# A change to a kernel

A Trainium2 kernel in Tile. Each change is traced through the code before it is run; then its result is given, and at the end why.

## The inputs

From the reference program:

~~~python
D_MODEL = 1024
BATCH = 1
SEQ = 512
DEPTH = 1
DEC_BATCH = 8
DEC_SEQ = 1
PAST_LEN = 4096
PAGE_SIZE = 128
N_META = 16
CHUNK = 128
ML_HEADS = 4
ML_DK = D_MODEL // ML_HEADS
ML_DV = D_MODEL // ML_HEADS
RT_HEADS = 4
RT_DK = D_MODEL // RT_HEADS
RT_DV = D_MODEL // RT_HEADS
ML_W = ML_HEADS * ML_DV
RT_W = RT_HEADS * RT_DV
D_FF = ((-(-8 * D_MODEL // 3) + 255) // 256) * 256
ROPE_BASE = 10000.0
ALPHA = (2 * DEPTH) ** 0.25
BETA = (8 * DEPTH) ** -0.25
LN_EPS = 1e-5
SPLIT_SIZES = (ML_HEADS * ML_DK, ML_HEADS * ML_DK, ML_W, ML_W, ML_HEADS, ML_HEADS,
               RT_HEADS * RT_DK, RT_HEADS * RT_DK, RT_W, RT_W, D_MODEL, D_MODEL)
D_IN = sum(SPLIT_SIZES)
kernel_name = "mlstm_retention_gated_hybrid_step"
_first_inputs = setup_inputs
_narrow_inputs = setup_inputs
~~~

The reference program's inputs, by name, type and shape:

~~~text
x_prompt: float32 [1, 512, 1024]
x_sample: float32 [8, 1, 1024]
state_mlstm_C: float32 [1, 8, 4, 256, 256]
state_mlstm_n: float32 [1, 8, 4, 256]
state_mlstm_m: float32 [1, 8, 4]
state_ret_S: float32 [1, 8, 4, 256, 256]
meta_tokens: float32 [16, 1024]
w_in: float32 [1, 1024, 10248]
b_in: float32 [1, 10248]
ml_norm_g: float32 [1, 1024]
rt_norm_g: float32 [1, 1024]
w_out: float32 [1, 1024, 1024]
ln1_g: float32 [1, 1024]
ln1_b: float32 [1, 1024]
w_gate: float32 [1, 1024, 2816]
w_up: float32 [1, 1024, 2816]
w_down: float32 [1, 2816, 1024]
ln2_g: float32 [1, 1024]
ln2_b: float32 [1, 1024]
~~~

## The kernel

This version passes the check below. Parts that the changes do not touch are left out, as marked.

~~~python
from collections import defaultdict
from contextlib import ExitStack
import numpy as np
import concourse.bass as bass
import concourse.tile as tile
from concourse import mybir
F32 = mybir.dt.float32
F32R = mybir.dt.float32r
I32 = mybir.dt.int32
AF = mybir.ActivationFunctionType
ALU = mybir.AluOpType
AX = mybir.AxisListType
PSUM = bass.MemoryType.PSUM
DRAM = bass.MemoryType.DRAM
D = 1024
NM = 16
T = 528
NB = 8
NT = T + NB
NQ = NT - NM
H = 4
FF = 22
ALPHA = 2 ** 0.25
EPS = 1e-5
STILE = []
# ... lines 26 to 31 left out
SW = _off
MID = 256
MIDC = (slice(256, 512), slice(656, 912))
DT = MID + NM
SEC = {"mq": 0, "mk": 1, "mv": 2, "mo": 3, "rq": 4, "rk": 5, "rv": 6, "rg": 7, "ga": 8, "gb": 9}
STREAM = [("mv", 0), ("mv", 1), ("mk", 0), ("mk", 1), ("mq", 0), ("mq", 1),
          ("rv", 0), ("rv", 1), ("rk", 0), ("rk", 1), ("rq", 0), ("rq", 1),
          ("mo", 0), ("ga", 0), ("mo", 1), ("ga", 1), ("rg", 0), ("rg", 1), ("gb", 0), ("gb", 1)]
NS = len(STREAM)
WIDE = ("mk", "mv", "rk", "rv")
C_BIN = 0
C_GML = C_BIN + H * NS
C_GRT = C_GML + 8
C_LN = C_GRT + 8
C_RW = C_LN + 32
C_BG = C_RW + 20
C_RS = C_BG + 1
C_N = C_RS + 8
WARM = 7
class Step:
    def __init__(self, unit, ks, rhs, halves, first, last, evac):
        self.unit = unit
        self.ks = ks
        self.rhs = rhs
        self.halves = halves
        self.first = first
        self.last = last
        self.evac = evac
def body(nc, tc, a, o):
    ctx = ExitStack()
    V = nc.vector
    G = nc.gpsimd
    A = nc.scalar
    PE = nc.tensor
    SP = nc.sync
    const = ctx.enter_context(tc.tile_pool(name="const", bufs=1))
    wp = ctx.enter_context(tc.tile_pool(name="w", bufs=3))
    dram = ctx.enter_context(tc.tile_pool(name="dram", bufs=1, space=DRAM))
    pmain = ctx.enter_context(tc.tile_pool(name="pmain", bufs=2, space=PSUM))
    paux = ctx.enter_context(tc.tile_pool(name="paux", bufs=2, space=PSUM))
    ctx.enter_context(tc.manual_schedule())
    def act(out, in_, func=AF.Copy, **kw):
        A.activation(out, in_, func, **kw)
    def tt(out, x, y, op, eng=None):
        (eng or V).tensor_tensor(out, x, y, op=op)
    def stt(out, x, s, y, op0, op1, **kw):
        V.scalar_tensor_tensor(out, x, s, y, op0=op0, op1=op1, **kw)
    def ts(out, x, s1, op0, s2=None, op1=None):
        if op1 is None:
            V.tensor_scalar(out, x, s1, None, op0=op0)
        else:
            V.tensor_scalar(out, x, s1, s2, op0=op0, op1=op1)
    def split(h, l, x):
        act(h, x)
        tt(l, x, h.bitcast(F32), ALU.subtract)
    def split_g(h, l, x):
        act(h, x)
        yield
        tt(l, x, h.bitcast(F32), ALU.subtract)
    pending = []
    def start(g):
        if g is not None and next(g, 0) is None:
            pending.append(g)
    def tick():
        now = pending[:]
        pending.clear()
        for g in now:
            start(g)
    def drain():
        while pending:
            tick()
    def aux():
        return paux.tile([128, 512], F32, name="aux")
    def acc():
        return paux.tile([128, 512], F32, name="acc")
    cols = const.tile([128, C_N], F32, name="cols")
    ident = const.tile([128, 128], F32, name="ident")
    ones = const.tile([128, 128], F32, name="ones")
    onesR = const.tile([128, 2], F32R, name="onesR")
    V.memset(ones, 1.0)
    V.memset(onesR.bitcast(F32), 1.0)
    raw, wH, wL, extra = {}, {}, {}, {}
    NU = a["wall"].shape[0]
    state = {"loaded": 0, "split": 0}
    def load_units(upto):
        while state["loaded"] < min(upto, NU):
            u = state["loaded"]
            raw[u] = wp.tile([128, 1024], F32, name="raw")
            SP.dma_start(raw[u], a["wall"][u])
            state["loaded"] += 1
    def split_units(upto):
        while state["split"] < min(upto, NU):
            u = state["split"]
            if u in extra:
                h, l = extra[u]()
            else:
                h = wp.tile([128, 1024], F32R, name="wH")
                l = wp.tile([128, 1024], F32R, name="wL")
            start(split_g(h, l, raw.pop(u)))
            wH[u], wL[u] = h, l
            state["split"] += 1
    def mm3(out, lh, ll, rh, rl, start, stop):
        PE.matmul(out, ll, rh, start=start, stop=False)
        PE.matmul(out, lh, rl, start=False, stop=False)
        PE.matmul(out, lh, rh, start=False, stop=stop)
    drv = {"ps": None, "evac": None}
    def flush():
        if drv["evac"] is not None:
            e = drv["evac"]
            drv["evac"] = None
            start(e())
    def prep(u):
        split_units(u + 3)
        load_units(u + 6)
    def run_step(st, side=None):
        if st.first:
            tick()
            flush()
            drv["ps"] = pmain.tile([128, 2, 512], F32, name="pp")
        ps = drv["ps"]
        n = len(st.ks)
        for i, (k, wsl) in enumerate(st.ks):
            if i % 2 == 0:
                if i or not st.first:
                    tick()
                if side:
                    side(i // 2)
            if i == n // 2:
                prep(st.unit)
            rh, rl = st.rhs(k)
            h, l = wH[st.unit][:, wsl], wL[st.unit][:, wsl]
            for pi, (w, r) in enumerate(((l, rh), (h, rl), (h, rh))):
                for hi, (lo, wd) in enumerate(st.halves):
                    PE.matmul(ps[:, hi, :wd], w, r[:, lo:lo + wd],
                              start=(st.first and i == 0 and pi == 0),
                              stop=(st.last and i == n - 1 and pi == 2))
        if st.last:
            ev = st.evac
            drv["evac"] = lambda: ev(ps)
    def run_pair(ks, rhs, lo, n, evac, side=None):
        tick()
        flush()
        ps = pmain.tile([128, 2, 512], F32, name="pp")
        last = len(ks) - 1
        for i, (k, ws) in enumerate(ks):
# ... lines 177 to 187 left out
    def newton_start(pool, v, shape):
        ti = pool.tile(shape, I32, name="nti")
        r = pool.tile(shape, F32, name="nr")
        ts(ti, v.bitcast(I32), 1, ALU.arith_shift_right)
        ts(r.bitcast(I32), ti, -1.0, ALU.mult, 1597463007.0, ALU.add)
        return r, pool.tile(shape, F32, name="nt")
    def newton(pool, v, shape):
        r, t = newton_start(pool, v, shape)
        for _ in range(3):
            tt(t, r, r, ALU.mult)
            stt(t, t, -0.5, v, ALU.mult, ALU.mult)
            stt(r, t, 1.5, r, ALU.add, ALU.mult)
        return r
    def newton_g(pool, v, shape):
        r, t = newton_start(pool, v, shape)
        for i in range(3):
            if i:
                yield
            tt(t, r, r, ALU.mult, G)
            tt(t, t, v, ALU.mult, G)
            G.tensor_scalar(t, t, -0.5, 1.5, op0=ALU.mult, op1=ALU.add)
            tt(r, r, t, ALU.mult, G)
        return r
    kcols = [(k, slice(k * 128, (k + 1) * 128)) for k in range(8)]
    mgd = dram.tile([128, 2, 4, NQ], F32, name="mgd")
    right = tc.alloc_tile_pool(name="mg", bufs=1, side="right")
    mgH = right.tile([128, 4, NQ], F32R, name="mgH")
    mgL = right.tile([128, 4, NQ], F32R, name="mgL")
    keep = tc.alloc_tile_pool(name="keep", bufs=1, side="right")
    sm = tc.alloc_tile_pool(name="sm", bufs=2, side="right")
    pa = ExitStack()
    wk = pa.enter_context(tc.tile_pool(name="wk", bufs=1))
    xp = pa.enter_context(tc.tile_pool(name="x", bufs=1))
    rows_p = tc.alloc_tile_pool(name="rows", bufs=1, side="right")
    xH = xp.tile([128, 8, NT], F32R, name="xH")
    xL = xp.tile([128, 8, NT], F32R, name="xL")
    def wt(name, shape, bufs, dt=F32):
        return (keep if name in ("tmp", "sg") else wk).tile(shape, dt, name=name, bufs=bufs)
    cs = wk.tile([128, 2, NT], F32, name="cs")
    gc = wk.tile([128, 3, 5, H], F32, name="gc")
    dsc = keep.tile([128, 3, H, NB], F32, name="dsc")
    nst = keep.tile([128, H, 2, NB], F32, name="nst")
    pnout = keep.tile([128, H, 2], F32, name="pnout")
    kH = wk.tile([128, 2, T], F32R, name="kH")
    kL = wk.tile([128, 2, T], F32R, name="kL")
    qH = wk.tile([128, 2, 512], F32R, name="qH")
    qL = wk.tile([128, 2, 512], F32R, name="qL")
    vH = wk.tile([128, 4, 258], F32R, name="vH")
    vL = wk.tile([128, 4, 258], F32R, name="vL")
    sH = wk.tile([128, SW], F32R, name="sH")
    sL = wk.tile([128, SW], F32R, name="sL")
    sw = wk.tile([128, SW], F32, name="sw")
    natr = keep.tile([128, 4, 256], F32, name="natr")
    ST = ((0, 16), (32, 48), (64, 80))
    vst = wk.tile([80, 4, 258], F32R, name="vst")
    kst = wk.tile([80, 256], F32R, name="kst")
    tri = wk.tile([80, 4, 128], F32R, name="tri")
# ... lines 245 to 253 left out
    wg = rows_p.tile([128, 8, 8], F32, name="wg")
    wgs = rows_p.tile([128, 8, 72], F32R, name="wgs")
    G.memset(wgs.bitcast(F32), 0.0)
    min_ = rows_p.tile([4, NB], F32, name="min")
    xs = [wt("raw2", [128, 2, NT], 4) for _ in range(4)]
    for u in range(2):
        raw[u] = wp.tile([128, 1024], F32, name="raw")
        wH[u] = wp.tile([128, 1024], F32R, name="wH")
        wL[u] = wp.tile([128, 1024], F32R, name="wL")
    state["loaded"] = state["split"] = 2
    warm = const.tile([128, 4], F32, name="warm")
# ... lines 265 to 283 left out
    first_ps = [pmain.tile([128, 2, 512], F32, name="pp") for _ in range(2)]
    gps = [aux(), aux()]
    GT = [(j, min(128, NT - 128 * j)) for j in range(5)]
# ... lines 287 to 311 left out
    gd = dram.tile([H, T], F32, name="gd")
    dd = dram.tile([1, 3 * H * NB], F32, name="dd")
    gs = {}
    def gate_in():
        li = rows_p.tile([8, NT], F32, name="li")
# ... lines 317 to 324 left out
        ps = aux()
# ... lines 326 to 328 left out
        f = rows_p.tile([128, 5, 4], F32, name="gf")
# ... lines 330 to 333 left out
    def gate_logs():
        f = gs["f"]
        u, z, z2, p = (rows_p.tile([128, 5, 4], F32, name=n) for n in ("gu", "gz", "gz2", "gp"))
# ... lines 337 to 348 left out
    def gate_tr():
        f = gs["f"]
        lf = rows_p.tile([4, NT], F32, name="lf")
        tail = acc()
        ps = aux()
# ... lines 354 to 361 left out
    def gate_rows():
        li, f = gs["li"][0:4], gs["lf"]
        B, av, g, m, on, ws = (rows_p.tile([4, T], F32, name=n) for n in ("B", "av", "g", "m", "on", "ws"))
# ... lines 365 to 371 left out
        ngt = rows_p.tile([4, 1], F32, name="ngt")
        ts(ngt, g[:, T - 1:T], -1.0, ALU.mult)
        act(ws, av, AF.Exp, bias=ngt)
        ts(ws, ws, 1.0 / 16, ALU.mult)
        gs.update(av=av, ws=ws, g=g, B=B, m=m, en=on)
    def gate_rows2():
# ... lines 378 to 387 left out
        dr = rows_p.tile([4, 3, NB], F32, name="dr")
        mm = rows_p.tile([4, NB], F32, name="mm")
        mn = rows_p.tile([4, NB], F32, name="mn")
# ... lines 391 to 403 left out
        G.dma_start(dsc.rearrange("p s h b -> p (s h b)"), dd.to_broadcast([128, 3 * H * NB]))
    def gate_cols(which):
        ps = aux()
        for s in which:
            src = gs[("av", "ws", "en")[s]]
            for j in range(4 if s == 2 else 5):
                lo, n = (NM + 128 * j, 128) if s == 2 else (128 * j, STILE[j][0])
                c = (s * 5 + j) * 4
                PE.transpose(ps[:n, c:c + 4], src[:, lo:lo + n], ident[:4, :4])
        pv = ps[:, 0:60].rearrange("p (s j h) -> p s j h", s=3, j=5)
        for s in which:
            V.tensor_copy(gc[:, s, 0:4, :], pv[:, s, 0:4, :])
            if s < 2:
                V.tensor_copy(gc[0:16, s, 4, :], pv[0:16, s, 4, :])
    tiles = [dict() for _ in range(H)]
    late = {}
    def lt(name, shape, bufs, dt=F32):
        if "p" not in late:
            rows_p.release()
            late["p"] = tc.alloc_tile_pool(name="late", bufs=1, side="right")
        return late["p"].tile(shape, dt, name=name, bufs=bufs)
    def nat(br):
        if br == "r":
            return natr
        if "nat" not in late:
            late["nat"] = lt("natm", [128, 4, 256], 1)
        return late["nat"]
    sched = defaultdict(list)
    def at(h, t, fn):
        sched[h * NS * 4 + t].append(fn)
    def bcol(h, b):
        c = C_BIN + h * NS + b
        return cols[:, c:c + 1]
    def ev_raw(h, b, sec, dt):
        br = sec[0]
# ... lines 439 to 455 left out
    def dcols(h, sec, r):
        d = tiles[h]
        br = sec[0]
        if sec[1] == "v":
            d["dc" + br] = sm.tile([128, 3, 2, NB], F32, name="dc")
        V.tensor_copy(d["dc" + br][:, "qkv".index(sec[1])], r[:, :, T:])
# ... lines 462 to 482 left out
    def ev_gate(h, b, sec, dt):
        def go(ps):
            d = tiles[h]
            sg = wt("tmp", [128, NT], 3)[:, :NQ] if sec != "mo" else wt("sg", [128, NQ], 4)
            act(sg.rearrange("p (a b) -> p a b", a=2), ps[:, :, :260], AF.Sigmoid, bias=bcol(h, b))
            if sec == "mo":
# ... lines 489 to 493 left out
            elif sec == "rg":
                t = wt("sg", [128, NQ], 4)
                stt(t.rearrange("p (a b) -> p a b", a=2), ps[:, :, :260], bcol(h, b),
                    sg.rearrange("p (a b) -> p a b", a=2), ALU.add, ALU.mult)
# ... lines 498 to 501 left out
    def transposed(src, js):
        ps = aux()
        for i, j in enumerate(js):
            m = STILE[j][0]
            for dt in range(2):
                PE.transpose(ps[:m, i * 256 + dt * 128:i * 256 + dt * 128 + 128],
                             src[:, dt, 128 * j:128 * j + m], ident)
        return ps
    def v_tr(h, br, js):
        m = STILE[js[0]][0]
        ps = transposed(tiles[h][br + "v"], js)
        n = len(js)
        x = ps[:m, :256 * n].rearrange("p (a b) -> p a b", a=n)
        if js == (4,):
            act(vst[0:16, 3, 0:256], ps[:16, :256])
            yield
            tt(vst[64:80, 3, 0:256], ps[:16, :256], vst[0:16, 3, 0:256].bitcast(F32), ALU.subtract)
            G.dma_start(vst[32:48, :, 0:256], vst[0:16, :, 0:256])
            return
        c = slice(js[0], js[0] + n)
        act(vH[:m, c, 0:256], x)
        yield
        tt(vL[:m, c, 0:256], x, vH[:m, c, 0:256].bitcast(F32), ALU.subtract)
        lo = max(js[0], 1)
        for (p, q), src in ((ST[0], vH), (ST[2], vL)):
            G.dma_start(vst[p:q, lo - 1:c.stop - 1, 0:256], src[0:16, lo:c.stop, 0:256])
    def k_tr(h, br, js):
        d = tiles[h]
        m = STILE[js[0]][0]
        ps = transposed(d[br + "k"], js)
        def w(j):
            if br == "m":
                return gc[:m, 1, j, h:h + 1]
            c = C_RW + h * 5 + j
            return cols[:m, c:c + 1]
        if js == (4,):
            for p, q in (ST[0], ST[2]):
                act(kst[p:q], ps[:16, :256], AF.Copy, scale=w(4))
            yield
            stt(kst[32:48], ps[:16, :256], w(4), kst[0:16].bitcast(F32), ALU.mult, ALU.subtract)
            return
        kwH = wt("kwH", [128, 2, 256], 2, F32R)
        kwL = wt("kwL", [128, 2, 256], 2, F32R)
        for i, j in enumerate(js):
            d["kw", j] = (kwH[:, i], kwL[:, i])
            act(kwH[:m, i], ps[:m, i * 256:(i + 1) * 256], AF.Copy, scale=w(j))
        yield
        for i, j in enumerate(js):
            stt(kwL[:m, i], ps[:m, i * 256:(i + 1) * 256], w(j), kwH[:m, i].bitcast(F32), ALU.mult, ALU.subtract)
    def kv_mm(h, br, js):
        d = tiles[h]
        mid = br == "r" and js[0] == 2
        if js[0] == 0 or mid:
            d["acc"] = [acc(), acc()]
        for j in js:
            for dt in range(2):
                c = slice(dt * 128, (dt + 1) * 128)
                out = d["acc"][dt][:, :258]
                if j == 4:
                    PE.matmul(out, kst[:, c], vst[:, 3, :], start=False, stop=True)
                else:
                    kwH, kwL = d["kw", j]
                    mm3(out, kwH[:, c], kwL[:, c], vH[:, j, :], vL[:, j, :], j == 0 or mid and j == 2, br == "r" and j == 1)
    def kv_mid(h):
        for dt in range(2):
            act(sH[:, MIDC[dt]], tiles[h]["acc"][dt][:, :256])
        yield
        for dt in range(2):
            c = MIDC[dt]
            tt(sL[:, c], tiles[h]["acc"][dt][:, :256], sH[:, c].bitcast(F32), ALU.subtract)
    def kv_out(h, br):
        d = tiles[h]
        out = o["pC"] if br == "m" else o["pS"]
        for dt in range(2):
            t = wt("tmp", [128, NT], 3)[:, :256]
            ps = d["acc"][dt]
            if br == "r":
                tt(t, ps[:, 0:256], sH[:, MIDC[dt]].bitcast(F32), ALU.add)
                tt(t, t, sL[:, MIDC[dt]].bitcast(F32), ALU.add, G)
            else:
                act(t, ps[:, 0:256])
                act(pnout[:, h, dt:dt + 1], ps[:, 256:257])
            G.dma_start(out[h, dt * 128:(dt + 1) * 128, :], t)
    def gload(h):
        d = tiles[h]
        d["G"] = wt("GD", [128, 2 * DT], 1)[:, :512]
        SP.dma_start(d["G"], gd[h:h + 1, NM:].to_broadcast([128, 512]))
    def dload(h):
        d = tiles[h]
        d["D"] = wt("GD", [128, 2 * DT], 1)
        SP.dma_start(d["D"], a["dtab"][h])
    def w_make(h, j):
        m, oc, off = STILE[j]
        n = 512 - oc
        act(sw[:m, off:off + n], tiles[h]["G"][:m, oc:], AF.Exp, bias=gc[:m, 0, j, h:h + 1], scale=-1.0)
        w = sw[:m, off:off + (112 if j == 0 else m)]
        G.affine_select(out=w, in_=w, pattern=[[1, 112 if j == 0 else m]], compare_op=ALU.is_ge, fill=0.0,
                        base=NM if j == 0 else 0, channel_multiplier=-1)
    def scores(h, br, j):
        m, oc, off = STILE[j]
        n = (512 if br == "m" or j > 1 else MID) - oc
        ps = aux()
        for dt in range(2):
            c = slice(128 * j, 128 * j + m)
            mm3(ps[:m, :n], kH[:, dt, c], kL[:, dt, c], qH[:, dt, oc:oc + n], qL[:, dt, oc:oc + n], dt == 0, dt == 1)
        x = sw[:m, off:off + n]
        if br == "m":
# ... lines 609 to 628 left out
    def pv(h, br, i):
        d = tiles[h]
        if i == 0:
            d["sum"] = sm.tile([128, 4], F32, name="sum")
            d["den"] = sm.tile([128, 4], F32, name="den")
        ps = acc()
        n = 258 if br == "m" else 256
        mid = br == "r" and i > 1
        if mid:
            for dt in range(2):
                c = slice(128 * i, 128 * i + 128)
                mm3(ps[:, :n], qH[:, dt, c], qL[:, dt, c], sH[:, MIDC[dt]], sL[:, MIDC[dt]], dt == 0, False)
        for j in range(2 if mid else 0, i + 1):
            m, oc, off = STILE[j]
# ... lines 643 to 650 left out
    def head_norm(h, br):
        d = tiles[h]
        x = nat(br)
        mean, sq, e = d["sum"], sm.tile([128, 4], F32, name="sq"), d["den"]
        G.tensor_scalar(mean, mean, -1.0 / 256, None, op0=ALU.mult)
        if br == "m":
            tt(e, e, e, ALU.mult, G)
            G.tensor_scalar(e, e, EPS, None, op0=ALU.mult)
        yield
        for i in range(4):
# ... lines 661 to 676 left out
    def back(h, br, et):
        ps = aux()
        for i in range(4):
            PE.transpose(ps[:, 128 * i:128 * (i + 1)], tiles[h]["nat" + br][:, i, et * 128:(et + 1) * 128], ident)
        return ps
    def gcol(h, br, et):
        c = (C_GML if br == "m" else C_GRT) + 2 * h + et
        return cols[:, c:c + 1]
    def dec_rows(h, br):
        d = tiles[h]
        dc = d["dc" + br]
        ps = aux()
        PE.transpose(ps[:32, :128], dc[:, 0:2].rearrange("p s t b -> p (s t b)"), ident)
        t = wt("tmp", [128, NT], 3)[:32, :128]
        act(t, ps[:32, :128])
        kq = dram.tile([32, 128], F32, name="kq%d%s" % (h, br))
        d["kq" + br] = kq
        G.dma_start(kq, t)
        vs = sm.tile([128, 2, NB], F32, name="vs")
        if br == "m":
            tt(vs, dc[:, 2], dsc[:, 1, h:h + 1, :].to_broadcast([128, 2, NB]), ALU.mult, G)
        else:
            G.tensor_scalar(vs, dc[:, 2], 1.0 / 16, None, op0=ALU.mult)
        d["vs" + br] = vs
        d["y" + br] = sm.tile([128, 2, NB], F32, name="y")
    def dec_load(h, br, b):
        d = tiles[h]
        c = lt("dC", [128, 512], 3)
        SP.dma_start(c, a["sC" if br == "m" else "sS"][h, :, b, :])
        k = lt("dkq", [128, 512], 3)
        row = d["kq" + br].rearrange("(s b) c -> b s c", b=NB)[b:b + 1]
        SP.dma_start(k.rearrange("p (s c) -> p s c", s=4), row.broadcast_to([128, 4, 128]))
        d["dC" + br, b] = (c, k)
    def dec_unit(h, br, b):
# ... lines 711 to 717 left out
        stt(c, c, w, t.rearrange("p a b -> p (a b)"), ALU.mult, ALU.add)
        G.dma_start(o["dC" if br == "m" else "dS"][h, :, b, :], c)
        for et in range(2):
            stt(t[:, et, :], c[:, et * 256:(et + 1) * 256], 1.0, k[:, 0:256], ALU.mult, ALU.mult,
                accum_out=d["y" + br][:, et, b:b + 1])
    def dec_stat1(h, br):
        d = tiles[h]
        y = d["y" + br]
        pk = sm.tile([128, 2, NB], F32, name="pk")
        tt(pk[:, 0], y[:, 0], y[:, 1], ALU.add, G)
        if br == "m":
            dc = d["dcm"]
            n1 = sm.tile([128, 2, NB], F32, name="n1")
            wc = dsc[:, 0, h:h + 1, :].to_broadcast([128, 2, NB])
            ws = dsc[:, 1, h:h + 1, :].to_broadcast([128, 2, NB])
            tt(n1, dc[:, 1], ws, ALU.mult, G)
            tt(nst[:, h], nst[:, h], wc, ALU.mult, G)
            tt(nst[:, h], nst[:, h], n1, ALU.add, G)
            tt(n1, nst[:, h], dc[:, 0], ALU.mult, G)
            tt(pk[:, 1], n1[:, 0], n1[:, 1], ALU.add, G)
        d["pk" + br] = pk
    def dec_stat2(h, br):
        d = tiles[h]
        y, pk = d["y" + br], d["pk" + br]
        w = 2 * NB if br == "m" else NB
        ps = aux()
        PE.matmul(ps[:, :w], ones, pk.rearrange("p a b -> p (a b)")[:, :w], start=True, stop=True)
        yc = sm.tile([128, 2, NB], F32, name="yc")
        for et in range(2):
            stt(yc[:, et], ps[:, 0:NB], -1.0 / 256, y[:, et], ALU.mult, ALU.add)
        d["yc" + br] = yc
        y2 = sm.tile([128, 2, NB], F32, name="y2")
        tt(y2, yc, yc, ALU.mult, G)
        tt(y2[:, 0], y2[:, 0], y2[:, 1], ALU.add, G)
        d["y2" + br] = y2
        if br == "m":
            dn = sm.tile([128, NB], F32, name="dn")
            act(dn, ps[:, NB:2 * NB])
            da = sm.tile([128, NB], F32, name="da")
            tt(da, dn, dn, ALU.mult, G)
            G.tensor_scalar(da, da, EPS, None, op0=ALU.mult)
            yield
            yield
            tt(da, da, dsc[:, 2, h, :], ALU.max)
            d["da"] = da
    def dec_stat3(h, br):
        d = tiles[h]
        ps = aux()
        PE.matmul(ps[:, :NB], ones, d["y2" + br][:, 0], start=True, stop=True)
        v8 = sm.tile([128, NB], F32, name="v8")
        if br == "m":
# ... lines 769 to 773 left out
        hd = sm.tile([128, 2, NB], F32, name="hd")
# ... lines 775 to 777 left out
    def merge_a(h, dt):
        d = tiles[h]
        ps = back(h, "m", dt)
        sg = d["sA", dt]
        stt(sg[:, :512], ps, gcol(h, "m", dt), sg[:, :512], ALU.mult, ALU.mult)
        tt(sg[:, 512:], d["hdm"][:, dt], sg[:, 512:], ALU.mult)
    def gated_b(h, dt, t):
        d = tiles[h]
        ps = back(h, "r", dt)
        sg = d["sB", dt]
        stt(t[:, :512], ps, gcol(h, "r", dt), sg[:, :512], ALU.mult, ALU.mult)
        if h < H - 1:
            tt(t[:, 512:], d["hdr"][:, dt], sg[:, 512:], ALU.mult)
    def to_mg(h, dt, t, c=slice(0, NQ)):
        k = (2 * h + dt) % 4
        tt(t, t, tiles[h]["sA", dt][:, c], ALU.add)
        act(mgH[:, k, c], t)
        yield
        tt(mgL[:, k, c], t, mgH[:, k, c].bitcast(F32), ALU.subtract)
    def merge_b(h, dt):
        t = wt("tmp", [128, NT], 3)[:, :NQ]
        gated_b(h, dt, t)
        yield
        yield from to_mg(h, dt, t)
    def ev_last_gate(ps):
        d = tiles[H - 1]
        b = C_BIN + H * NS - 1
        sg = wt("tmp", [128, NT], 3)[:, :NQ]
        d["sgl"] = sg
        for hi in range(2):
            act(sg[:, hi * 260:hi * 260 + 260], ps[:, hi, :260], AF.Sigmoid, bias=cols[:, b:b + 1])
        c = slice(0, 260)
        t = d["sB", 1][:, c]
        tt(t, t, sg[:, c], ALU.mult)
        for _ in to_mg(H - 1, 1, t, c):
            pass
    def last_dec(dt):
        d = tiles[H - 1]
        t = d["sB", dt]
        tt(t[:, 512:], d["hdr"][:, dt], t[:, 512:], ALU.mult)
        c = slice(260, NQ)
        if dt == 1:
            tt(t[:, c], t[:, c], d["sgl"][:, c], ALU.mult)
        yield from to_mg(H - 1, dt, t[:, c], c)
    at(0, 8, gate_in)
    at(0, 11, gate_logs)
    at(0, 14, gate_tr)
    at(0, 15, gate_rows)
    at(0, 17, gate_rows2)
    at(0, 20, lambda: gate_cols((0, 1)))
    at(0, 24, lambda: gate_cols((2,)))
    JP = ((0, 1), (2, 3), (4,))
    VT = {"m": (9, 11, 13), "r": (37, 39, 41)}
    KT = {"m": (18, 20, 22), "r": (46, 48, 50)}
    DEC = {"m": (33, 35, 37, 42, 47, 52, 56, 59), "r": (64, 67, 70, 73, 76, 79, 82, 85),
           "last": (58, 60, 62, 64, 66, 68, 70, 72)}
    KV = {"m": (21, 23, 25), "r": (50, 54, 56)}
    SC = {"m": 28, "r": 56}
    DROW = {"m": 27, "r": 54}
    ROT = {"rk": (37, 38, 41, 42, 43, 44), "rq": (45, 46, 49, 50, 51, 52)}
    for h in range(H):
        for br in "mr":
            P = lambda f, *x, h=h, br=br: (lambda: f(h, br, *x))
            late0 = 4 if h == 0 and br == "m" else 0
            for i, js in enumerate(JP):
                at(h, VT[br][i] + late0, P(v_tr, js))
                at(h, KT[br][i] + late0, P(k_tr, js))
                at(h, KV[br][i] + late0, P(kv_mm, js))
            at(h, KV[br][2] + 1 + late0, P(kv_out))
            s0 = SC[br] + late0 // 2
            if br == "m":
                at(h, 20 if h == 0 else 10, lambda h=h: gload(h))
                at(h, 36, lambda h=h: dload(h))
                for j in range(5):
                    at(h, s0 - 6 + j, lambda h=h, j=j: w_make(h, j))
            else:
                at(h, KV[br][0] + 1, lambda h=h: kv_mid(h))
                for sec in ("rk", "rq"):
                    for i, t in enumerate(ROT[sec]):
                        at(h, t, lambda h=h, sec=sec, i=i: rotary(h, sec, i))
            for j in range(5):
                at(h, s0 + j, P(scores, j))
# ... lines 860 to 862 left out
            at(h, DROW[br], P(dec_rows))
            for b, tb in enumerate(DEC[br if h < H - 1 or br == "m" else "last"]):
                at(h, max(tb - 5, DROW[br] + 1), P(dec_load, b))
                at(h, tb, P(dec_unit, b))
# ... lines 867 to 875 left out
            if br == "m":
                at(h, 69, lambda h=h: merge_a(h, 0))
                at(h, 71, lambda h=h: merge_a(h, 1))
            elif h < H - 1:
                at(h, 98, lambda h=h: merge_b(h, 0))
                at(h, 100, lambda h=h: merge_b(h, 1))
            else:
                for dt, t in ((0, 74), (1, 76)):
                    at(h, t, lambda h=h, dt=dt: gated_b(h, dt, tiles[h]["sB", dt]))
                    at(h, 90 + dt, lambda dt=dt: last_dec(dt))
                at(h, 79, lambda h=h: to_mg(h, 0, tiles[h]["sB", 0][:, :260], slice(0, 260)))
    def side_at(t):
        def go(i):
            for fn in sched.pop(t + i, ()):
                start(fn())
        return go
    def mg_store():
        G.dma_start(mgd[:, 0], mgH.bitcast(F32))
        G.dma_start(mgd[:, 1], mgL.bitcast(F32))
    def mg_load(c):
        if "mg" not in late:
            late["p"].release()
            late["mg"] = tc.alloc_tile_pool(name="mg0", bufs=1, side="right")
            late["mgx"] = late["mg"].tile([128, 2, 4, NQ], F32R, name="mg0")
        for i in range(2):
            SP.dma_start(late["mgx"][:, i, :, c].bitcast(F32), mgd[:, i, :, c])
    at(1, 104, mg_store)
    at(H - 1, 92, lambda: (G.dma_start(o["pn"], pnout), None)[1])
    at(H - 1, 93, lambda: (G.dma_start(o["dn"], nst), None)[1])
    at(H - 1, 74, lambda: mg_load(slice(0, 260)))
    at(H - 1, 86, lambda: mg_load(slice(260, NQ)))
    def rhs_mg(k):
        if k < 4:
            m = late["mgx"]
            return m[:, 0, k, :], m[:, 1, k, :]
        return mgH[:, k - 4, :], mgL[:, k - 4, :]
    def rhs_x(k):
        return xH[:, k, :], xL[:, k, :]
    unit = 0
    for h in range(H):
        for b, (sec, dt) in enumerate(STREAM):
            if h == 0 and b < 2:
                start(ev_raw(h, b, sec, dt)(first_ps[b]))
                split_units(3 + b)
# ... lines 920 to 924 left out
            else:
                ev = ev_gate(h, b, sec, dt) if h < H - 1 or b < NS - 1 else ev_last_gate
            run_step(Step(unit, kcols, rhs_x, halves, True, True, ev), side_at((h * NS + b) * 4))
            unit += 1
    pa.close()
    pb = ExitStack()
    zp = pb.enter_context(tc.tile_pool(name="z", bufs=1))
    bt = pb.enter_context(tc.tile_pool(name="bt", bufs=1))
    z = zp.tile([128, 8, NQ], F32, name="z")
    x1_pool = tc.alloc_tile_pool(name="x1", bufs=1)
    x1H = x1_pool.tile([128, 8, NQ], F32R, name="x1H")
    x1L = x1_pool.tile([128, 8, NQ], F32R, name="x1L")
    wz = tc.alloc_tile_pool(name="wz", bufs=1)
    wx = tc.alloc_tile_pool(name="wx", bufs=1)
    U2 = unit
    UF = unit + 8
    for i in (U2 + 3, UF + 3):
        extra[i] = lambda: (wz.tile([128, 1024], F32R, name="wzH"), wz.tile([128, 1024], F32R, name="wzL"))
    for i in range(4, 8):
        extra[U2 + i] = lambda: (wx.tile([128, 1024], F32R, name="wxH", bufs=4),
                                 wx.tile([128, 1024], F32R, name="wxL", bufs=4))
    Ssum = zp.tile([128, NQ], F32, name="Ssum")
    def add_sum(j, s, eng=None):
        if j == 1:
            tt(Ssum[:, s], z[:, 0, s], z[:, 1, s], ALU.add, eng)
        elif j > 1:
            tt(Ssum[:, s], Ssum[:, s], z[:, j, s], ALU.add, eng)
    def centre(mean, js, s, sq):
        for j in js:
            tt(z[:, j, s], z[:, j, s], mean, ALU.subtract)
            sq[j] = bt.tile([128, 260], F32, name="sq", bufs=8)
            act(sq[j], z[:, j, s], AF.Square)
    def fold(sq, js, eng=None):
        for j in js[1:]:
            tt(sq[js[0]], sq[js[0]], sq[j], ALU.add, eng)
    def token_cols(src, k):
        pc = k[0]
        for i in range(5):
            PE.matmul(pc[:52, k[1] + i:k[1] + i + 1], src[:, i * 52:(i + 1) * 52], ones[:, 0:1], start=True, stop=True)
    def over_tokens(r):
        pr = aux()
        for i in range(5):
            PE.transpose(pr[:, i * 52:(i + 1) * 52], r[:, i:i + 1].to_broadcast([52, 128]), ident[:52, :52])
        return pr
    def layer_norm(lo, finish, slow=False):
        n = 260
        s = slice(lo, lo + n)
        ps = aux()
        PE.matmul(ps[:, :n], ones, Ssum[:, s], start=True, stop=True)
        mean = bt.tile([128, 260], F32, name="mean", bufs=1)
        act(mean, ps[:, :n], AF.Copy, scale=1.0 / D)
# ... lines 976 to 986 left out
        vc = bt.tile([52, 5], F32, name="vc", bufs=1)
# ... lines 988 to 994 left out
    def gain(which, j):
        c = C_LN + which * 16 + j
        return cols[:, c:c + 1], cols[:, c + 8:c + 9]
    def ln1_finish(pr, s):
        for j in range(10):
            if j < 8:
                g, b = gain(0, j)
                stt(z[:, j, s], z[:, j, s], g, pr, ALU.mult, ALU.mult)
                act(z[:, j, s], z[:, j, s], AF.Identity, bias=b)
                act(x1H[:, j, s], z[:, j, s])
            if j >= 2:
                i = j - 2
                tt(x1L[:, i, s], z[:, i, s], x1H[:, i, s].bitcast(F32), ALU.subtract, G if i % 2 else V)
            if j == 4:
                yield
    def ln2_finish(pr, s):
# ... lines 1011 to 1015 left out
        rb = bt.tile([128, 260], F32, name="rb", bufs=1)
# ... lines 1017 to 1024 left out
    def steps(gen, when):
        cnt = [0]
        def go(i):
            for _ in range(when.count(cnt[0])):
                next(gen, None)
            cnt[0] += 1
        return go
    def ev2(u, lo):
        def go(ps):
            s = slice(lo, lo + 260)
            v = z[:, 2 * u:2 * u + 2, s]
            stt(v, v, ALPHA, ps[:, :, :260], ALU.mult, ALU.add)
            add_sum(2 * u, s, G if u < 3 else V)
            add_sum(2 * u + 1, s, G if u < 3 else V)
        return go
    def out_ks(u):
        return [(k, tuple((U2 + 2 * u + r, slice(k * 128, (k + 1) * 128)) for r in range(2)))
                for k in (4, 5, 6, 0, 1, 2, 3, 7)]
    def units_at(first, when):
        when = list(when)
        cnt = [0]
        def go(i):
            for n, t in enumerate(when):
                if t == cnt[0]:
                    split_units(first + n + 1)
                    load_units(first + n + 4)
            cnt[0] += 1
        return go
    def each(*fs):
        def go(i):
            for f in fs:
                f(i)
        return go
    def load_z(j):
        SP.dma_start(z[:, j, :], a["xT"][:, j, NM:])
# ... lines 1060 to 1068 left out
    for u in range(4):
        run_pair(out_ks(u), rhs_mg, 260, 260, ev2(u, 260), side)
    wx.release()
    late["mg"].release()
    sm.release()
    keep.release()
    right.release()
    hp = tc.alloc_tile_pool(name="h", bufs=1, side="right")
    hH = hp.tile([128, FF, NQ], F32R, name="hH")
    hL = hp.tile([128, FF, NQ], F32R, name="hL")
    full = [(0, 260), (260, 260)]
    NP = 4
    for i in range(2 * NP - 4):
        def hx(i=i):
            r = slice(FF - 2 - 2 * i, FF - 2 * i)
            return tuple(t[:, r, :].rearrange("p a b -> p (a b)")[:, :1024] for t in (hH, hL))
        extra[UF + 4 + i] = hx
    def rhs_x1(k):
        return x1H[:, k, :], x1L[:, k, :]
    def rhs_h(k):
        return hH[:, k, :], hL[:, k, :]
    gt = {}
    def ev_g(i):
        def go(ps):
            g = bt.tile([128, NQ], F32, name="gt", bufs=2)
            v3 = g.rearrange("p (a b) -> p a b", a=2)
            act(v3, ps[:, :, :260], AF.Sigmoid)
            tt(v3, v3, ps[:, :, :260], ALU.mult)
            gt[i] = g
        return go
    def ev_u(i):
        def go(ps):
            g = gt.pop(i)
            v3 = g.rearrange("p (a b) -> p a b", a=2)
            tt(v3, v3, ps[:, :, :260], ALU.mult)
            split(hH[:, i, :], hL[:, i, :], g)
        return go
    def ev_gu(i, lo):
        def go(ps):
            g = bt.tile([128, NQ], F32, name="gt", bufs=2)[:, :260]
            act(g, ps[:, 0, :260], AF.Sigmoid)
            yield
            tt(g, g, ps[:, 0, :260], ALU.mult)
            tt(g, g, ps[:, 1, :260], ALU.mult)
            yield from split_g(hH[:, i, lo:lo + 260], hL[:, i, lo:lo + 260], g)
        return go
    side = each(units_at(UF + 4, (1, 3, 5, 7)), steps(layer_norm(260, ln1_finish), (3, 4, 5, 7, 10, 13, 14)))
    for lo in (0, 260):
        for i in range(NP):
            ks = [(k, ((UF + 2 * i, c), (UF + 2 * i + 1, c))) for k, c in kcols]
            if lo and 0 < i < 3:
                split_units(UF + 2 * NP + i)
                load_units(UF + 2 * NP + i + 3)
            run_pair(ks, rhs_x1, lo, 260, ev_gu(i, lo), side if lo == 0 else None)
    unit = UF + 2 * NP
    for i in range(NP, FF):
        run_step(Step(unit, kcols, rhs_x1, full, True, True, ev_g(i)))
        run_step(Step(unit + 1, kcols, rhs_x1, full, True, True, ev_u(i)))
        unit += 2
    wz.release()
    x1_pool.release()
    def ev_d(j):
        def go(ps):
            v3 = z[:, j, :].rearrange("p (a b) -> p a b", a=2)
            stt(v3, v3, ALPHA, ps[:, :, :260], ALU.mult, ALU.add)
            add_sum(j, slice(0, NQ))
        return go
    wy = tc.alloc_tile_pool(name="wy", bufs=4)
    UL = NU - 6
    for i in range(4):
        extra[UL + i] = lambda: (wy.tile([128, 1024], F32R, name="wyH"), wy.tile([128, 1024], F32R, name="wyL"))
    for j in range(6):
        k0 = 0
        for n in (8, 8, 6):
            ks = [(k0 + i, slice(i * 128, (i + 1) * 128)) for i in range(n)]
            run_step(Step(unit, ks, rhs_h, full, k0 == 0, n == 6, ev_d(j)))
            k0 += n
            unit += 1
    ks = [(k, tuple((UL + 3 * i + k // 8, slice(k % 8 * 128, k % 8 * 128 + 128)) for i in range(2))) for k in range(FF)]
    sA, sB = slice(0, 260), slice(260, NQ)
    def ev_pair(ps):
        stt(z[:, 6:8, sA], z[:, 6:8, sA], ALPHA, ps[:, :, :260], ALU.mult, ALU.add)
        add_sum(6, sA)
        add_sum(7, sA)
    split_units(NU - 1)
    load_units(NU)
    split_units(NU)
    run_pair(ks, rhs_h, 0, 260, ev_pair)
    def ev_six(ps):
        stt(z[:, 6, sB], z[:, 6, sB], ALPHA, ps[:, 0, :260], ALU.mult, ALU.add)
        add_sum(6, sB)
    tail = {}
    def seven():
        ps = aux()
        PE.matmul(ps[:, :260], ones, Ssum[:, sB], start=True, stop=True)
        mean = bt.tile([128, 260], F32, name="mean", bufs=1)
        act(mean, ps[:, :260], AF.Copy, scale=1.0 / 896)
# ... lines 1166 to 1174 left out
        tail["sq"] = sq
    lnA = layer_norm(0, ln2_finish, True)
    side = each(steps(lnA, (2, 3, 4, 6, 10, 11, 12, 16)), steps(seven(), (13, 14, 15, 18)))
    run_pair([(k, ws[:1]) for k, ws in ks], rhs_h, 260, 260, ev_six, side)
    last_ps = {}
    run_pair([(k, ws[1:]) for k, ws in ks], rhs_h, 260, 260, lambda ps: last_ps.update(ps=ps), side)
    tick()
    flush()
# ... lines 1183 to 1185 left out
    sq[7] = bt.tile([128, 260], F32, name="sq", bufs=8)
# ... lines 1187 to 1189 left out
    pd = aux()
    PE.matmul(pd[:, :260], ones, z7, start=True, stop=True)
    tt(sq[4], sq[4], sq[7], ALU.add)
    dc = bt.tile([52, 5], F32, name="dc", bufs=1)
    act(dc, pc[:52, 0:5], AF.Square, scale=1.0 / D)
    db = bt.tile([128, 260], F32, name="mean", bufs=1)
    act(db, pd[:, :260], AF.Copy, scale=1.0 / D)
    pv2 = acc()
    token_cols(sq[4], (pv2, 0))
    for _ in lnA:
        pass
    tt(z[:, 0, sB], z[:, 0, sB], db, ALU.subtract)
    vc = bt.tile([52, 5], F32, name="vc", bufs=1)
    stt(vc, pv2[:52, 0:5], 1.0 / D, dc, ALU.mult, ALU.subtract)
    ts(vc, vc, EPS, ALU.add)
    r = newton(bt, vc, [52, 5])
    for j in range(4, 8):
        tt(z[:, j, sB], z[:, j, sB], db, ALU.subtract, G)
    for j in range(1, 4):
        tt(z[:, j, sB], z[:, j, sB], db, ALU.subtract)
    pr = over_tokens(r)
    rb = bt.tile([128, 260], F32, name="rb", bufs=1)
    act(rb, pr[:, :260])
    for j in (4, 6):
        tt(z[:, j, sB], z[:, j, sB], rb, ALU.mult, G)
    for j in (0, 1, 2, 3, 5, 4, 7, 6):
        g, b = gain(1, j)
        if j not in (4, 6):
            tt(z[:, j, sB], z[:, j, sB], pr[:, :260], ALU.mult)
        if j in (1, 5, 7):
            ts(z[:, j, sB], z[:, j, sB], g, ALU.mult, b, ALU.add)
        else:
            act(z[:, j, sB], z[:, j, sB], AF.Identity, bias=b, scale=g)
        js = {0: (0, 1), 1: (1, 2), 3: (2, 4), 4: (4, 6), 7: (7, 8), 6: (6, 7)}.get(j)
        if js:
            SP.dma_start(o["yT"][:, js[0]:js[1], sB], z[:, js[0]:js[1], sB])
    wy.release()
    hp.release()
    pb.close()
    ctx.close()
def _gammas():
    lg = np.log1p(-np.exp2(-5.0 - np.arange(H, dtype=np.float32))).astype(np.float32)
    return lg
GAMMA = np.exp(_gammas()).astype(np.float32)
def _constants():
    lg = _gammas()
    inv = (10000.0 ** (-np.arange(0, 256, 2, dtype=np.float64) / 256)).astype(np.float32)
    pos = np.concatenate([np.arange(T), np.full(NB, 4096)]).astype(np.float32)
    ang = (pos[None, :] * inv[:, None]).astype(np.float32)
    cs = np.stack([np.cos(ang), np.sin(ang)], axis=1).astype(np.float32)
    u = np.arange(T, dtype=np.float32)[None, :] - np.arange(128, dtype=np.float32)[:, None]
    ch = np.where(u >= 0, np.exp((T - 1.0 - MID - np.arange(128))[None, :, None] * lg[:, None, None]), 0)
    dt = np.where(u >= 0, np.exp(np.maximum(u, 0)[None] * lg[:, None, None]), 0).astype(np.float32) / np.float32(16)
    w = np.exp(((T - 1.0) - np.arange(T))[None, :] * lg[:, None]).astype(np.float32) / np.float32(16)
    rw = np.zeros((128, H, 5), np.float32)
    for j in range(5):
        n = min(128, T - 128 * j)
        rw[:n, :, j] = w[:, 128 * j:128 * j + n].T
    dt = np.concatenate([dt[:, :, :DT], ch[:, :, :DT].astype(np.float32) / np.float32(16)], axis=2).astype(np.float32)
    t = np.stack([NM + 128 * i + np.arange(128) for i in (2, 3)], axis=1)
    rs = np.exp((t[:, None, :] - (T - 1.0)) * lg[None, :, None]).astype(np.float32)
    return cs, dt, rw.reshape(128, 20), rs.reshape(128, 8)
def _pack(inp):
# ... lines 1253 to 1258 left out
    def colsof(h, sec, dt):
        s = start[sec] + h * 256 + dt * 128
        return slice(s, s + 128)
    def unit(w):
        k = w.shape[0] // 128
        u = np.zeros((128, 1024), np.float32)
        u[:, :k * w.shape[1]] = w.reshape(k, 128, w.shape[1]).transpose(1, 0, 2).reshape(128, -1)
        return u
    wo, wgt, wup, wd = g["w_out"][0], g["w_gate"][0], g["w_up"][0], g["w_down"][0]
    units, bcols = [], []
    for h in range(H):
        for b, (sec, dt) in enumerate(STREAM):
            c = colsof(h, sec, dt)
            units.append(unit(wi[:, c]))
            bcols.append(bi[c])
    units += [unit(wo[:, 128 * j:128 * (j + 1)]) for j in range(8)]
    for i in range(FF):
        c = slice(128 * i, 128 * (i + 1))
        units += [unit(wgt[:, c]), unit(wup[:, c])]
    for j in range(8):
        k0 = 0
        for n in (8, 8, 6):
            units.append(unit(wd[k0 * 128:(k0 + n) * 128, 128 * j:128 * (j + 1)]))
            k0 += n
    cs, dtab, rw, rs = _constants()
    cols = np.zeros((128, C_N), np.float32)
    cols[:, C_BIN:C_BIN + H * NS] = np.stack(bcols, axis=1)
    for c, n in ((C_GML, "ml_norm_g"), (C_GRT, "rt_norm_g"), (C_LN, "ln1_g"), (C_LN + 8, "ln1_b"),
                 (C_LN + 16, "ln2_g"), (C_LN + 24, "ln2_b")):
        cols[:, c:c + 8] = g[n][0].reshape(8, 128).T
    cols[:, C_RW:C_RW + 20] = rw
    cols[:, C_RS:C_RS + 8] = rs
    cols[0:8, C_BG] = bi[4096:4104]
    def st(s):
        return np.ascontiguousarray(
            s[0].transpose(1, 3, 0, 2).reshape(H, 2, 128, NB, 256).transpose(0, 2, 3, 1, 4).reshape(H, 128, NB, 512))
    return {
        "xT": xT,
        "wall": np.stack(units),
        "wg": np.ascontiguousarray(wi[:, 4096:4104].reshape(8, 128, 8).transpose(1, 0, 2)),
        "cols": cols,
# ... lines 1300 to 1307 left out
OUTS = {
    "yT": (128, 8, NQ),
    "pC": (H, 256, 256),
    "pS": (H, 256, 256),
    "pn": (128, H, 2),
    "pm": (H, 1),
    "dC": (H, 128, NB, 512),
# ... lines 1315 to 1318 left out
def kernel(**inputs):
    import concourse.bacc as _bacc
    from concourse.bass_utils import run_bass_kernel_spmd as _run
    arr = _pack(inputs)
    nc = _bacc.Bacc("TRN2", target_bir_lowering=False, num_devices=1)
    a = {n: nc.dram_tensor(n, v.shape, mybir.dt.from_np(v.dtype), kind="ExternalInput").ap() for n, v in arr.items()}
    o = {n: nc.dram_tensor(n, s, F32, kind="ExternalOutput").ap() for n, s in OUTS.items()}
    with tile.TileContext(nc) as tc:
        body(nc, tc, a, o)
    r = _run(nc, [arr], core_ids=[0]).results[0]
    y = r["yT"].transpose(2, 1, 0).reshape(NQ, D)
    def unst(s):
        return np.ascontiguousarray(
            s.reshape(H, 128, NB, 2, 256).transpose(2, 0, 4, 3, 1).reshape(1, NB, H, 256, 256))
    pn = r["pn"].transpose(1, 2, 0).reshape(1, 1, H, 256)
    dn = r["dn"].transpose(3, 1, 2, 0).reshape(1, NB, H, 256)
    return (np.ascontiguousarray(y[:512])[None], np.ascontiguousarray(y[512:])[:, None],
            r["pC"][None, None], np.ascontiguousarray(pn), r["pm"].reshape(1, 1, H), r["pS"][None, None],
            unst(r["dC"]), np.ascontiguousarray(dn), np.ascontiguousarray(r["dm"].T)[None], unst(r["dS"]))
~~~

## The check

Each version is built for the chip and then run in the instruction-level simulator with its race detector on. The run must end, and the outputs must be finite and agree with the reference within bounds. A version can fail by a data race, a semaphore race, a deadlock, NaN or inf, wrong values, a read of memory that it has not written, or a refusal by the build. The simulator fills memory that was never written with NaN and refuses most reads of bytes that still belong to an earlier tile. Tile gives a tile its slot at its first write; tiles of one tag take their slots in the order in which the code first writes them, while other ready work may be reordered; a deadlock over slots is found when the kernel is built. The race detector takes semaphore waits and drains, with what follows from them, as order. Queue order serves between TensorE's matmuls and transposes, except in the row-tile case below; on another engine it does not order a compute instruction's write after an earlier compute instruction's read, whatever the distance. It also counts as data races, when nothing orders them, two engines on one PSUM bank and 32-partition quadrant, reads included; two matmuls from different row tiles of one tiling mode into one bank and quadrant; and two Pool instructions in which different Q7 cores both read or both write the same 16 partitions, the cores being counted from each operand's start partition. A wait on an engine's compute instruction covers its earlier compute instructions. Most reads of SBUF or PSUM bytes last written under another tensor's name are refused, padding included.

## Change 1, to the kernel above

~~~diff
--- before.py
+++ after.py
@@ -542,6 +542,7 @@
             return
         kwH = wt("kwH", [128, 2, 256], 2, F32R)
         kwL = wt("kwL", [128, 2, 256], 2, F32R)
+        d["kwt", js[0]] = (kwH, kwL)
         for i, j in enumerate(js):
             d["kw", j] = (kwH[:, i], kwL[:, i])
             act(kwH[:m, i], ps[:m, i * 256:(i + 1) * 256], AF.Copy, scale=w(j))
@@ -569,6 +570,36 @@
         for dt in range(2):
             c = MIDC[dt]
             tt(sL[:, c], tiles[h]["acc"][dt][:, :256], sH[:, c].bitcast(F32), ALU.subtract)
+    LATE = 1
+    kvd = dram.tile([128, 4, 4, 258], F32, name="kvd")
+    kve = dram.tile([80, 2, 258], F32, name="kve")
+    def kv_save(h, br, js):
+        if js == (4,):
+            G.dma_start(kve[:, 0, :256], kst.bitcast(F32))
+            G.dma_start(kve[:, 1], vst[:, 3, :].bitcast(F32))
+            return
+        c = slice(js[0], js[0] + 2)
+        for i in range(2):
+            G.dma_start(kvd[:, i, c, :256], tiles[h]["kwt", js[0]][i].bitcast(F32))
+        for i, x in ((2, vH), (3, vL)):
+            G.dma_start(kvd[:, i, c], x[:, c].bitcast(F32))
+    def kv_load(pool):
+        m = pool.tile([128, 4, 4, 258], F32R, name="kvm")
+        e = pool.tile([80, 2, 258], F32R, name="kve")
+        for i in range(4):
+            n = 256 if i < 2 else 258
+            SP.dma_start(m[:, i, :, :n].bitcast(F32), kvd[:, i, :, :n])
+        SP.dma_start(e[:, 0, :256].bitcast(F32), kve[:, 0, :256])
+        SP.dma_start(e[:, 1].bitcast(F32), kve[:, 1])
+        return m, e
+    def kv_late(m, e):
+        ps = pmain.tile([128, 2, 512], F32, name="pp")
+        for dt in range(2):
+            c = slice(dt * 128, (dt + 1) * 128)
+            for j in range(4):
+                mm3(ps[:, dt, :258], m[:, 0, j, c], m[:, 1, j, c], m[:, 2, j, :], m[:, 3, j, :], j == 0, False)
+            PE.matmul(ps[:, dt, :258], e[:, 0, c], e[:, 1, :], start=False, stop=True)
+        return ps
     def kv_out(h, br):
         d = tiles[h]
         out = o["pC"] if br == "m" else o["pS"]
@@ -831,6 +862,7 @@
     KT = {"m": (18, 20, 22), "r": (46, 48, 50)}
     DEC = {"m": (33, 35, 37, 42, 47, 52, 56, 59), "r": (64, 67, 70, 73, 76, 79, 82, 85),
            "last": (58, 60, 62, 64, 66, 68, 70, 72)}
+    KVS = (21, 23, 25)
     KV = {"m": (21, 23, 25), "r": (50, 54, 56)}
     SC = {"m": 28, "r": 56}
     DROW = {"m": 27, "r": 54}
@@ -842,8 +874,12 @@
             for i, js in enumerate(JP):
                 at(h, VT[br][i] + late0, P(v_tr, js))
                 at(h, KT[br][i] + late0, P(k_tr, js))
-                at(h, KV[br][i] + late0, P(kv_mm, js))
-            at(h, KV[br][2] + 1 + late0, P(kv_out))
+                if br == "m" and h == LATE:
+                    at(h, KVS[i], P(kv_save, js))
+                else:
+                    at(h, KV[br][i] + late0, P(kv_mm, js))
+            if br == "r" or h != LATE:
+                at(h, KV[br][2] + 1 + late0, P(kv_out))
             s0 = SC[br] + late0 // 2
             if br == "m":
                 at(h, 20 if h == 0 else 10, lambda h=h: gload(h))
@@ -900,7 +936,6 @@
         for i in range(2):
             SP.dma_start(late["mgx"][:, i, :, c].bitcast(F32), mgd[:, i, :, c])
     at(1, 104, mg_store)
-    at(H - 1, 92, lambda: (G.dma_start(o["pn"], pnout), None)[1])
     at(H - 1, 93, lambda: (G.dma_start(o["dn"], nst), None)[1])
     at(H - 1, 74, lambda: mg_load(slice(0, 260)))
     at(H - 1, 86, lambda: mg_load(slice(260, NQ)))
@@ -1133,10 +1168,12 @@
             stt(v3, v3, ALPHA, ps[:, :, :260], ALU.mult, ALU.add)
             add_sum(j, slice(0, NQ))
         return go
-    wy = tc.alloc_tile_pool(name="wy", bufs=4)
+    wy = tc.alloc_tile_pool(name="wy", bufs=3)
     UL = NU - 6
-    for i in range(4):
+    for i in range(3):
         extra[UL + i] = lambda: (wy.tile([128, 1024], F32R, name="wyH"), wy.tile([128, 1024], F32R, name="wyL"))
+    kvp = tc.alloc_tile_pool(name="kvp", bufs=1)
+    kvx = kv_load(kvp)
     for j in range(6):
         k0 = 0
         for n in (8, 8, 6):
@@ -1144,7 +1181,7 @@
             run_step(Step(unit, ks, rhs_h, full, k0 == 0, n == 6, ev_d(j)))
             k0 += n
             unit += 1
-    ks = [(k, tuple((UL + 3 * i + k // 8, slice(k % 8 * 128, k % 8 * 128 + 128)) for i in range(2))) for k in range(FF)]
+    ks = [(k, tuple((UL + 2 * (k // 8) + i, slice(k % 8 * 128, k % 8 * 128 + 128)) for i in range(2))) for k in range(FF)]
     sA, sB = slice(0, 260), slice(260, NQ)
     def ev_pair(ps):
         stt(z[:, 6:8, sA], z[:, 6:8, sA], ALPHA, ps[:, :, :260], ALU.mult, ALU.add)
@@ -1196,6 +1233,7 @@
     act(db, pd[:, :260], AF.Copy, scale=1.0 / D)
     pv2 = acc()
     token_cols(sq[4], (pv2, 0))
+    late_ps = kv_late(*kvx)
     for _ in lnA:
         pass
     tt(z[:, 0, sB], z[:, 0, sB], db, ALU.subtract)
@@ -1208,6 +1246,11 @@
     for j in range(1, 4):
         tt(z[:, j, sB], z[:, j, sB], db, ALU.subtract)
     pr = over_tokens(r)
+    t = bt.tile([128, NQ], F32, name="gt", bufs=2)[:, :512].rearrange("p (a b) -> p a b", a=2)
+    act(t, late_ps[:, :, :256])
+    act(pnout[:, LATE, :], late_ps[:, :, 256:257].rearrange("p a b -> p (a b)"))
+    SP.dma_start(o["pC"][LATE].rearrange("(a p) c -> p a c", a=2), t)
+    SP.dma_start(o["pn"], pnout)
     rb = bt.tile([128, 260], F32, name="rb", bufs=1)
     act(rb, pr[:, :260])
     for j in (4, 6):
@@ -1223,6 +1266,7 @@
         js = {0: (0, 1), 1: (1, 2), 3: (2, 4), 4: (4, 6), 7: (7, 8), 6: (6, 7)}.get(j)
         if js:
             SP.dma_start(o["yT"][:, js[0]:js[1], sB], z[:, js[0]:js[1], sB])
+    kvp.release()
     wy.release()
     hp.release()
     pb.close()
@@ -1280,6 +1324,7 @@
         for n in (8, 8, 6):
             units.append(unit(wd[k0 * 128:(k0 + n) * 128, 128 * j:128 * (j + 1)]))
             k0 += n
+    units[-6:] = [units[-6 + 3 * (i % 2) + i // 2] for i in range(6)]
     cs, dtab, rw, rs = _constants()
     cols = np.zeros((128, C_N), np.float32)
     cols[:, C_BIN:C_BIN + H * NS] = np.stack(bcols, axis=1)
~~~

### Trace

**1. The diff in order.**
- `k_tr` stores `d["kwt", js[0]]`, the two kw tiles of a pair.
- New DRAM tiles: `kvd` [128,4,4,258] and `kve` [80,2,258]. New functions: `kv_save` (Pool DMAs out), `kv_load` (SP DMAs in) and `kv_late` (matmuls into a `pp` tile).
- Schedule: for h = 1, br "m", `kv_save` at 21, 23, 25 replaces `kv_mm`, and `kv_out` goes.
- The `o["pn"]` store at (H-1, 92) is removed.
- `wy` goes from four buffers to three. `kvp` is allocated and `kv_load` called before the down steps.
- `ks` indexing of the last six units changes, and `_pack` permutes those units.
- `kv_late` is called after `token_cols`. Then come a `gt` tile, a write of `pnout[:, LATE, :]`, a store of `o["pC"][LATE]` and a store of `o["pn"]`.
- `kvp.release()` is added before `wy.release()`.

**2. Weight order.** Does the permutation match `ks`? New `units[-6+i]` is the old one at 3*(i%2)+i//2, giving 0, 3, 1, 4, 2, 5. The index `UL + 2*(k//8) + i` takes, for k = 0, UL and UL+1, old 0 and 3. For k = 8 it takes UL+2 and UL+3, old 1 and 4. For k = 21 it takes UL+4 and UL+5, old 2 and 5. These are columns j = 6 and j = 7 of the same k block. Closed by the arithmetic.

**3. Weight slots.** The last down step has unit UL-1, and `prep` splits up to UL+1, both in `wy`. `split_units(NU-1)` then does UL+2 (third `wy` slot), UL+3 and UL+4; `split_units(NU)` does UL+5. The last three take the three `wH` slots of UL-3, UL-2 and UL-1, whose matmuls are already issued. The count fits exactly: three and three.

**4. What is saved.** For (0,1), `kv_save` at 21 follows `k_tr` at 18; the second half of `k_tr`, which writes `kwL`, runs at the next tick. `vH` and `vL` come from VT 9 and 11, and are next written at 37. Each kw DMA moves 256 columns into `kvd[:, i, c, :256]`, and v moves 258. The second trip, js (2,3), has c = 2:4. For (4,), `kst` and `vst[:, 3, :]` are stored whole, 80 rows, the same rows and columns that the old `PE.matmul(out, kst[:, c], vst[:, 3, :])` took into the sum; their initial fill lies in left-out lines. All reads precede the next overwrite in code, which Tile tracks.

**5. What is loaded.** `kv_load` fills `m[:, i, :, :n]` with n = 256 for the two kw blocks. `kv_late` takes c = 0:128 or 128:256 of blocks 0 and 1 and all 258 of 2 and 3, so the unwritten two columns are not read. `e[:, 0, :256]` and `e[:, 1]` cover both operands. Every byte read was written under these names.

**6. PSUM.** `pp` has two slots of two banks; `aux` and `acc`, two of one bank each, make eight. The two last `run_pair` calls take both `pp` slots; `kv_late` takes the earlier one, whose `ev_six` was flushed by the second `run_pair`. In `kv_late`, each dt has its own bank, with start at j = 0 only in the first of the three matmuls, then thirteen products (12 + 1), the last with stop. The Trainium skill's PSUM page limits a zero region to one bank, so dt = 1 cannot clear dt = 0. The reads are by ScalarE, which may read PSUM.

**7. Space.** At the new point `wy` + `kvp` is 3*8192 + 16512 + 2064 = 43152 bytes. The passing code held there `x1` (33280) and `wz` (8192), 41472, beside the same `z`, `bt` and `hp`. The peak rises by about 1.7 KB. Known tiles: 36864 (w) + 18720 (z, Ssum) + 91520 (hp) + 43152 + about 1.8 KB (const) + about 14.6 KB (bt) comes near 206.6 KB against about 212,800 bytes. The `bt` tiles in left-out lines cannot be counted; no refusal follows from what is printed.

**8. `gt` and pC.** `t` is [128, 2, 256] out of a 520-column tile, written by ACT from `late_ps[:, :, :256]`, then stored to `o["pC"][1]` as (a p) c, row a*128+p. The old `kv_out` wrote the same rows. No reader sees columns 512:520.

**9. `pnout`.** Where does it live? `pnout = keep.tile([128, H, 2], F32, name="pnout")`. The old store at (H-1, 92) ran before `keep.release()`. That release stands after the output projection, unchanged:
`keep.release()` / `right.release()` / `hp = tc.alloc_tile_pool(name="h", bufs=1, side="right")`.
The new `act(pnout[:, LATE, :], ...)` and `SP.dma_start(o["pn"], pnout)` come after all of FF and the down projection, with `hp` live. The diff does not move the tile into another pool.

**10. Does `hp` cover those bytes?** From the right end, `mgH` and `mgL` take 2*8320 = 16640 bytes. `keep` holds `tmp` 3*2144, `sg` 4*2080, `natr` 4096, `dsc` 384, `nst` 256 and `pnout` 32, under 20 KB plus any unseen small tiles. `hH` and `hL` take 2*45760 = 91520 from the same end once `right` is released. `pnout` therefore lies inside `hp`'s range.

**11. What follows.** Tile releases a tile only after all its accessors, and it traces the whole body before scheduling. The release of `pnout` then depends on the late ACT write and the SP store. The first write to `hH` or `hL` needs the range that `pnout` occupies, so it waits on that release. The late ACT write reads `late_ps`, made by `kv_late` matmuls, which under `manual_schedule` stand on PE behind the down matmuls that read `hH`. So the `hH` write waits for `pnout`'s release, that waits for the late write, and that waits for the `hH` readers: a cycle, found at build.

**12. The other reading.** If the release were taken at `keep.release()` with only the accessors known then, `hp` would overwrite columns h = 0, 2 and 3 of `pnout`. The final store would read bytes last written under `hH` or `hL`, a refused read. Only h = 1 is rewritten late, so no ordering rescues the other three.

**13. Weighing.** The permutation, slots, PSUM groups and saved operands close. The use of `pnout` after its pool's release is certain on every schedule. The forecast is a slot deadlock at the build; a refused read of another tile's bytes is the second candidate.

Verdict before the run: it deadlocks (chance of passing: 4 in 100).

### Result

The version deadlocked.

~~~text
DeadlockException: Deadlock detected!
Tile raw_8863 (needed by I-8864, InstDMACopy from kernel.py::120) is waiting for a slot of tag 'raw' (without tag= or offset=, a tile's tag is its name) of pool 'w' (bufs=3); all of that tag's slots are held by raw_8641, raw_8679, raw_8731.
If the tiles on a line above must be live at the same time, raise bufs= for their tag or give some of them another tag.
  line 1371, in kernel: with tile.TileContext(nc) as tc:
~~~

## Trying a fix

Step 11 found it: `pnout` in `keep` blocks `hH` and `hL`. The message shows the queue behind: likely splits into `hx` blocks stall, so raw_8641, raw_8679 and raw_8731 keep all three `raw` slots from raw_8863. `pnout` needs a pool that outlives the late store.

~~~diff
--- before.py
+++ after.py
@@ -228,5 +228,5 @@
     dsc = keep.tile([128, 3, H, NB], F32, name="dsc")
     nst = keep.tile([128, H, 2, NB], F32, name="nst")
-    pnout = keep.tile([128, H, 2], F32, name="pnout")
+    pnout = const.tile([128, H, 2], F32, name="pnout")
     kH = wk.tile([128, 2, T], F32R, name="kH")
     kL = wk.tile([128, 2, T], F32R, name="kL")
~~~

`const` stays open until `ctx.close()`, so `hp` no longer covers `pnout`, and the columns of the other three heads survive until the final store. The earlier phase only moves 32 bytes from one side to the other. The down phase gains 32 bytes, against several thousand spare in step 7's count, though left-out `bt` tiles are uncounted. Weight slots, `pp` slots and the saved operands hold on a recount; an unseen late fault is the remaining risk. Chance of passing: 88 in 100.

The patched version passed the check.

The pass confirms that `pnout`'s place in `keep` was the fault: with only its pool changed the kernel builds and the outputs agree; the patched version was not run on a chip. It does not confirm which tiles stalled in `raw`, where the try guessed. The patch cures the fault and gives up no part of the change; it holds 32 bytes per partition of `const` through the later phases. Storing the other heads' columns before `keep.release()`, with a late tile in `bt` for the moved head, is another place to mend.

## Why change 1 failed

The rule that decides the case is the language's slot handling: a tile's bytes are free only after its last access, wherever the release of its pool stands in the code, and a later pool's first write over them waits for that. In the kernel before the change, the whole-tile store at (H-1, 92) was the protection: it made the last access to `pnout` fall before `hH` and `hL` were written.

On a chip. The build stops while the instructions are being ordered, so no program exists and nothing reaches a chip.

The trace in hindsight. Steps 9 to 11 decided it, and the result bears them out. Step 11 leaves out the link to the message: weight splits through `hx` also write `hH` and `hL`, which is likely how the jam surfaces at `raw`. Step 4 rested on the left-out fill of `vst` and `kst`, step 7 on unseen `bt` tiles. The deadlock settles step 12's alternative reading against a refused read. The pass of the patched version bears out the slot count of step 3 and settles the space doubt of step 7, since all other lines of the change ran as they stand.

To carry over. When a change moves work to the end of a kernel, check for each older tile it still touches whether its pool is released earlier and a later pool reuses the bytes for data that the moved work itself waits on. A deadlock message may then name a jammed upstream tag instead of that tile.
